# A change to a kernel

A Trainium2 kernel in Tile. Each change is traced through the code before it is run; then its result is given, and at the end why.

## The inputs

From the reference program:

~~~python
D_MODEL = 2048
BATCH = 1
SEQ = 256
DEPTH = 1
DEC_BATCH = 1
DEC_SEQ = 32
PAST_LEN = 128
CHUNK = 64
N_HEADS = 16
QK_NOPE = 128
QK_ROPE = 64
V_HEAD = 128
Q_LORA = 512
KV_LORA = 512
POOL_WINDOWS = (2, 4, 8, 16)
POOL_GROUPS = len(POOL_WINDOWS)
POOL_WIDTH = D_MODEL // 2
POOL_GC = POOL_WIDTH // POOL_GROUPS
POOL_HIST = max(POOL_WINDOWS) - 1
D_FF = 5632
N_BRANCH = 2
D_IN = POOL_WIDTH + Q_LORA + KV_LORA + QK_ROPE + N_BRANCH * D_MODEL
ROPE_THETA = 10000.0
EPS = 1e-6
Q_BLOCK = 128
SM_SCALE = (QK_NOPE + QK_ROPE) ** -0.5
NEG_INF = -1e30
kernel_name = 'hybrid_pool_mla_macaron_stream_step'
_first_inputs = setup_inputs
_narrow_inputs = setup_inputs
~~~

The reference program's inputs, by name, type and shape:

~~~text
x_prompt: float32 [1, 256, 2048]
x_sample: float32 [1, 32, 2048]
cache_ckv: float32 [1, 1, 128, 512]
cache_krope: float32 [1, 1, 128, 64]
state_pool: float32 [1, 1, 15, 1024]
g_ffn1: float32 [1, 2048]
w1_gate: float32 [1, 2048, 5632]
w1_up: float32 [1, 2048, 5632]
w1_down: float32 [1, 5632, 2048]
g_mix: float32 [1, 2048]
w_in: float32 [1, 2048, 6208]
g_q_lat: float32 [1, 512]
g_kv_lat: float32 [1, 512]
w_uq: float32 [1, 512, 16, 192]
w_uk: float32 [1, 512, 16, 128]
w_uv: float32 [1, 512, 16, 128]
w_o_attn: float32 [1, 2048, 2048]
w_pool: float32 [1, 4, 256, 256]
pool_scale: float32 [1, 1024]
w_pool_out: float32 [1, 1024, 2048]
w_out: float32 [1, 2048, 2048]
g_ffn2: float32 [1, 2048]
w2_gate: float32 [1, 2048, 5632]
w2_up: float32 [1, 2048, 5632]
w2_down: float32 [1, 5632, 2048]
g_final: float32 [2048]
~~~

## The kernel

This version passes the check below.

~~~python
from contextlib import ExitStack
import concourse.bass as bass
import concourse.tile as tile
from concourse import mybir
from concourse.masks import make_identity
from concourse._compat import with_exitstack
F32 = mybir.dt.float32
F32R = mybir.dt.float32r
AF = mybir.ActivationFunctionType
ALU = mybir.AluOpType
AX = mybir.AxisListType
P = 128
D = 2048
KD = D // P
SEQ = 256
DEC = 32
T = SEQ + DEC
PAST = 128
S = T + PAST
FF = 5632
KF = FF // P
HEADS = 16
NOPE = 128
ROPE = 64
LAT = 512
KL = LAT // P
WINDOWS = (2, 4, 8, 16)
HIST = 15
EPS = 1e-6
SCALE = (NOPE + ROPE) ** -0.5
CHUNKS = ((0, 11), (11, 22), (22, 33), (33, 44))
TB = T // 3
T_BUFS = 78
RAW_BUFS = 5
SPLIT_BUFS = 4
LOAD_AHEAD = 5
SPLIT_AHEAD = 2
PIECE = 512
WARM = 9
@with_exitstack
def kernel_body(ctx: ExitStack, tc: tile.TileContext, i, o):
    nc = tc.nc
    pe, dve, act, pool, sp = nc.tensor, nc.vector, nc.scalar, nc.gpsimd, nc.sync
    cst = ctx.enter_context(tc.tile_pool(name="cst", bufs=1))
    tp = ctx.enter_context(tc.tile_pool(name="tp", bufs=T_BUFS))
    wraw = ctx.enter_context(tc.tile_pool(name="wraw", bufs=RAW_BUFS))
    wsp = ctx.enter_context(tc.tile_pool(name="wsp", bufs=SPLIT_BUFS))
    sm = ctx.enter_context(tc.tile_pool(name="sm", bufs=4))
    b2 = ctx.enter_context(tc.tile_pool(name="b2", bufs=2))
    b3 = ctx.enter_context(tc.tile_pool(name="b3", bufs=3))
    b4 = ctx.enter_context(tc.tile_pool(name="b4", bufs=4))
    psa = ctx.enter_context(tc.tile_pool(name="psa", bufs=8, space=bass.MemoryType.PSUM))
    hspill = tc.dram_tile([KD, P, T], F32, name="hspill")
    def col(name, dt=F32):
        return tp.tile([P, T], dt, tag="t", name=name)
    def acc():
        return psa.tile([P, 512], F32, tag="acc", name="acc")
    def f(ap):
        return ap.bitcast(F32)
    steps = []
    due = []
    now = [0]
    queued = []
    piece = [None]
    packed = set()
    def step(fn, src=None, n=0, load=None, split=None):
        if src is not None and load is None and queued:
            load = queued.pop(0)
        steps.append((src, n, fn, load, split, piece[0]))
    def later(lag, fn):
        due.append((now[0] + lag, fn))
    def run():
        weighted = [k for k, s in enumerate(steps) if s[0] is not None]
        raws, splits = {}, {}
        at = [0, 0, 0]
        def load_to(n):
            while at[0] < min(n, len(weighted)):
                k = weighted[at[0]]
                src, m, _, extra, _, _ = steps[k]
                if extra is not None:
                    extra()
                raw = wraw.tile([P, 1024], F32, tag="raw", name="raw")
                (act if at[0] < 2 else sp).dma_start(out=raw[:, :m], in_=src)
                raws[k] = raw
                at[0] += 1
        def split_some(n, count):
            while at[1] < min(n, len(weighted)) and count:
                k = weighted[at[1]]
                m, extra = steps[k][1], steps[k][4]
                if k not in splits:
                    if extra is not None:
                        extra()
                    splits[k] = (wsp.tile([P, 1024], F32R, tag="whi", name="whi"),
                                 wsp.tile([P, 1024], F32R, tag="wlo", name="wlo"))
                    at[2] = 0
                c = slice(at[2], m if steps[k][5] is None else min(m, at[2] + steps[k][5]))
                if k in packed:
                    hi, raw = (w[:, c].rearrange("p (j c) -> p j c", c=P) for w in (splits[k][0], raws[k]))
                    split_into(hi[:, :, :64], hi[:, :, 64:], raw[:, :, :64])
                else:
                    split_into(splits[k][0][:, c], splits[k][1][:, c], raws[k][:, c])
                at[2] = c.stop
                count -= 1
                if c.stop == m:
                    raws.pop(k)
                    at[1] += 1
        done = 0
        load_to(LOAD_AHEAD)
        start()
        for k, (src, n, fn, _, _, late) in enumerate(steps):
            now[0] = k
            load_to(done + 1 + LOAD_AHEAD)
            split_some(done + 1, 99)
            if late is None:
                split_some(done + 1 + SPLIT_AHEAD, 99)
            if src is not None:
                fn(*splits.pop(k))
                done += 1
            else:
                fn()
            ready = [d for d in due if d[0] <= k]
            due[:] = [d for d in due if d[0] > k]
            for _, g in ready:
                g()
            if late is not None:
                split_some(done + SPLIT_AHEAD, 1 if src is None else 2)
        while due:
            ready = list(due)
            due.clear()
            for _, g in ready:
                g()
    def mac(out, hi, lo, wcol, xh, xl, first, last):
        c = slice(wcol, wcol + P)
        pe.matmul(out, hi[:, c], xh, start=first, stop=False)
        pe.matmul(out, hi[:, c], xl, start=False, stop=False)
        pe.matmul(out, lo[:, c], xh, start=False, stop=last)
    def linear(blocks, xs, post, lag=1, n=T):
        st = {}
        nk = sum(b[2] for b in blocks)
        def body(k0, kn, hi, lo):
            if "ps" not in st:
                st["ps"] = acc()
                st["n"] = 0
            xh, xl = xs()
            for j in range(kn):
                mac(st["ps"][:, :n], hi, lo, j * P, xh[k0 + j], xl[k0 + j], st["n"] == 0, st["n"] == nk - 1)
                st["n"] += 1
            if st["n"] == nk:
                later(lag, lambda: post(st["ps"]))
        for src, k0, kn in blocks:
            step(lambda hi, lo, k0=k0, kn=kn: body(k0, kn, hi, lo), src, kn * P)
    def halves(w, m):
        return [(w[m, 0], 0, 8), (w[m, 1], 8, 8)]
    def split_act(src, scale_col, name):
        hi, lo = col(name + "h", F32R), col(name + "l", F32R)
        act.activation(hi, src, AF.Copy, scale=scale_col)
        dve.scalar_tensor_tensor(out=lo, in0=src, scalar=scale_col, in1=f(hi), op0=ALU.mult, op1=ALU.subtract)
        return hi, lo
    def split_into(hi, lo, src):
        act.copy(hi, src)
        dve.tensor_tensor(out=lo, in0=src, in1=f(hi), op=ALU.subtract)
    def split_dve(src, name):
        hi, lo = col(name + "h", F32R), col(name + "l", F32R)
        dve.tensor_copy(hi, src)
        dve.tensor_tensor(out=lo, in0=src, in1=f(hi), op=ALU.subtract)
        return hi, lo
    def square_into(st, src, apart=False):
        sq = col("sq")
        act.activation(sq, src, AF.Square)
        if "ss" not in st:
            st["ss"] = [sq]
        elif apart:
            st["ss"].append(sq)
        else:
            dve.tensor_tensor(out=st["ss"][0], in0=st["ss"][0], in1=sq, op=ALU.add)
    def keep_warm(n):
        ps = acc()
        for _ in range(n):
            pe.matmul(ps[:, :P], ones, ones, start=True, stop=True)
    def norm_part(st, x, first, last, cols):
        if first:
            st["sum"] = acc()
        for j in range(3):
            pe.matmul(st["sum"][:TB, j : j + 1], x[:, cols[j]], ones[:, 0:1],
                      start=first and j == 0, stop=last and j == 2)
    def norm_sum(st, width, cols):
        for n in range(st.get("done", 0), len(st["ss"])):
            norm_part(st, st["ss"][n], n == 0, n == len(st["ss"]) - 1, cols)
        ps = st["sum"]
        v = sm.tile([TB, 3], F32, tag="v", name="v")
        dve.tensor_scalar(v, ps[:TB, 0:3], 1.0 / width, EPS, op0=ALU.mult, op1=ALU.add)
        r = sm.tile([TB, 3], F32, tag="r3", name="r3")
        pool.tensor_tensor(out=r, in0=v, in1=mhalf, op=ALU.pow)
        st["r3"] = r
    blocks3 = [slice(j * TB, (j + 1) * TB) for j in range(3)]
    every3 = [slice(j, T, 3) for j in range(3)]
    def norm_spread(st):
        ps = acc()
        for j, c in enumerate(blocks3):
            pe.matmul(ps[:, c], st["r3"][:, j : j + 1].to_broadcast([TB, P]), ident[:TB, :TB], start=True, stop=True)
        st["r"] = ps[:, :T]
    def norm(st, width, name, scale=1.0):
        norm_sum(st, width, every3)
        r = st["r3"]
        if scale != 1.0:
            pool.tensor_scalar_mul(out=r, in0=r, scalar1=scale)
        through = tc.dram_tile([TB, 3], F32, name=name)
        sp.dma_start(out=through, in_=r)
        st["r"] = col("r")
        sp.dma_start(out=st["r"], in_=through.rearrange("p j -> (p j)").unsqueeze(0).to_broadcast([P, T]))
    def rope_rows(hd):
        return slice(64 * (hd % 2), 64 * (hd % 2) + 64)
    ident = cst.tile([P, P], F32, name="ident")
    ones = cst.tile([P, P], F32, name="ones")
    mhalf = cst.tile([TB, 3], F32, name="mhalf")
    prompt_p = [[cst.tile([P, (b + 1) * P], F32, name=f"p{q}{b}") for b in range(2)] for q in range(2)]
    gains = {n: cst.tile([P, w], F32, name=n) for n, w in
             (("g1", KD), ("gm", KD), ("g2", KD), ("gf", KD), ("gq", KL), ("gkv", KL), ("psc", 8))}
    cosT = cst.tile([P, T], F32, name="cosT")
    sinT = cst.tile([P, T], F32, name="sinT")
    inv16 = cst.tile([P, 4, 16], F32, name="inv16")
    hist = cst.tile([P, 8, HIST], F32, name="hist")
    krz = [cst.tile([P, S], F32, name=f"krz{j}") for j in range(2)]
    krh = cst.tile([P, SEQ], F32R, name="krh")
    krl = [cst.tile([P, SEQ], F32R, name=f"krl{j}") for j in range(2)]
    ckvh = cst.tile([P, KL, S], F32R, name="ckvh")
    ckvl = cst.tile([P, KL, S], F32R, name="ckvl")
    ckvn = cst.tile([P, KL, P], F32R, name="ckvn")
    pfar = cst.tile([P, P], F32, name="pfar")
    pnew = cst.tile([P, P], F32, name="pnew")
    osam = cst.tile([P, P], F32, name="osam")
    h = {}
    x1, x2, x3 = ({}, {}), ({}, {}), ({}, {})
    n1, n2, n3, n4, nkv, nq = {}, {}, {}, {}, {}, {}
    def enter(k, src, gain, xs, st):
        xs[0][k], xs[1][k] = split_act(src, gain[:, k : k + 1], "x")
        square_into(st, src)
    def ffn(wg, wu, wd, xs, st, last, name, together=None):
        extra = [lambda: norm(st, D, name)]
        ahead = False
        for c, (f0, f1) in enumerate(CHUNKS):
            mid = ({}, {})
            sv = {}
            def post_g(ps, m, sv=sv):
                z = col("z")
                dve.tensor_tensor(out=z, in0=ps[:, :T], in1=st["r"], op=ALU.mult)
                sv[m] = col("s")
                act.activation(sv[m], z, AF.Silu)
            def post_u(ps, m, sv=sv, mid=mid):
                u = col("u")
                dve.tensor_tensor(out=u, in0=ps[:, :T], in1=st["r"], op=ALU.mult)
                g = col("g")
                dve.tensor_tensor(out=g, in0=u, in1=sv.pop(m), op=ALU.mult)
                mid[0][m], mid[1][m] = split_dve(g, "m")
            if together is not None and c == 0:
                f0 += 2
                together(post_g, post_u)
            for m in range(f0, f1):
                for w, post in ((wg, post_g), (wu, post_u)):
                    linear(halves(w, m), lambda: xs, lambda ps, m=m, post=post: post(ps, m),
                           lag=5 if extra else 3 if ahead else 1)
                    ahead = bool(extra)
                    if extra:
                        step(extra.pop())
            f0 = CHUNKS[c][0]
            for m in range(KD):
                blocks = []
                k = f0
                while k < f1:
                    n = min(6, f1 - k)
                    blocks.append((wd[m, :, k * P : (k + n) * P], k, n))
                    k += n
                def post_d(ps, m=m, fin=(c == len(CHUNKS) - 1)):
                    dve.scalar_tensor_tensor(out=h[m], in0=ps[:, :T], scalar=0.5, in1=h[m], op0=ALU.mult, op1=ALU.add)
                    if fin:
                        last(m)
                linear(blocks, lambda mid=mid: mid, post_d)
    def start():
        dve.memset(ones, 1.0)
        act.copy(pfar, ones)
        keep_warm(WARM)
        make_identity(nc, ident)
        dve.memset(mhalf, -0.5)
        for p in prompt_p:
            for b in range(2):
                dve.memset(p[b][0:64, b * P + 64 :], 0.0)
        for j in range(2):
            other = slice(64 - 64 * j, 128 - 64 * j)
            pool.memset(krz[j][other], 0.0)
            pool.memset(f(krl[j][other]), 0.0)
        pool.memset(pnew[64:], 0.0)
    def load_gains():
        for n in ("gm", "g2", "gf", "gq", "gkv", "psc"):
            sp.dma_start(out=gains[n], in_=i[n])
    def first_tiles(post_g, post_u):
        ps = []
        def load_x(k):
            if k == 0:
                sp.dma_start(out=gains["g1"], in_=i["g1"])
            h[k] = col("h")
            sp.dma_start(out=h[k], in_=i["x"][:, k, :])
        def split_x(k):
            g = gains["g1"][:, k : k + 1]
            if k:
                x1[0][k], x1[1][k] = split_act(h[k], g, "x")
                return
            hi, lo = x1[0][k], x1[1][k] = col("xh", F32R), col("xl", F32R)
            dve.tensor_scalar_mul(out=hi, in0=h[k], scalar1=g)
            dve.scalar_tensor_tensor(out=lo, in0=h[k], scalar=g, in1=f(hi), op0=ALU.mult, op1=ALU.subtract)
        def body(k, hi, lo):
            if k == 0:
                ps.extend(acc() for _ in range(4))
            c = [slice(j * P, j * P + P) for j in range(4)]
            xh, xl = x1[0][k], x1[1][k]
            if k < 2:
                for j in range(4):
                    pe.matmul(ps[j][:, :T], hi[:, c[j]], xh, start=k == 0, stop=False)
                    pe.matmul(ps[j][:, :T], hi[:, c[j]], xl, start=False, stop=False)
                for j in range(4):
                    pe.matmul(ps[j][:, :T], lo[:, c[j]], xh, start=False, stop=False)
            else:
                for j in range(4):
                    mac(ps[j][:, :T], hi, lo, j * P, xh, xl, False, k == KD - 1)
            square_into(n1, h[k])
            if k == KD - 1:
                for j, post in enumerate((post_g, post_g, post_u, post_u)):
                    later(7, lambda j=j, post=post: post(ps[j], j % 2))
        for k in range(KD):
            step(lambda hi, lo, k=k: body(k, hi, lo), i["ws"][k], 512, lambda k=k: load_x(k), lambda k=k: split_x(k))
        queued.append(load_gains)
        for t, n in ((cosT, "cos"), (sinT, "sin"), (inv16, "inv16"), (hist, "hist")):
            queued.append(lambda t=t, n=n: sp.dma_start(out=t, in_=i[n]))
        queued.append(lambda: [sp.dma_start(out=krz[j][rope_rows(j), T:], in_=i["krpast"][rope_rows(j)]) for j in range(2)])
    def to_mix(m):
        enter(m, h[m], gains["gm"], x2, n2)
        pool.dma_start(out=hspill[m], in_=h[m])
        del h[m]
    ffn(i["wg1"], i["wu1"], i["wd1"], x1, n1, to_mix, "r1", together=first_tiles)
    pooled = ({}, {})
    def past_latents():
        act.activation(ckvn[:, :, 2 * DEC :], ones[:, : 2 * DEC].unsqueeze(1).to_broadcast([P, KL, 2 * DEC]), AF.Copy, scale=0.0)
        for k in range(KL):
            c = b4.tile([P, PAST], F32, tag="kn", name="past")
            sp.dma_start(out=c, in_=i["ckvpast"][:, k, :])
            act.copy(ckvh[:, k, T:], c)
            dve.tensor_tensor(out=ckvl[:, k, T:], in0=c, in1=f(ckvh[:, k, T:]), op=ALU.subtract)
    def post_z(ps, j):
        g, w = j // 2, WINDOWS[j // 2]
        z = b4.tile([P, SEQ + DEC + 2 * HIST], F32, tag="kn", name="z")
        pool.memset(z[:, 0:HIST], 0.0)
        pool.tensor_copy(z[:, HIST + SEQ : 2 * HIST + SEQ], hist[:, j, :])
        parts = ((HIST, 0, SEQ), (2 * HIST + SEQ, SEQ, DEC))
        for a, t0, n in parts:
            dve.tensor_tensor(out=z[:, a : a + n], in0=ps[:, t0 : t0 + n], in1=n2["r"][:, t0 : t0 + n], op=ALU.mult)
        width = SEQ + DEC + 2 * HIST
        cur, k = z, 1
        while k < w:
            nxt = b3.tile([P, width], F32, tag="vs", name="win")
            lo = 2 * k - 1
            pool.tensor_tensor(out=nxt[:, lo:], in0=cur[:, lo:], in1=cur[:, lo - k : width - k], op=ALU.add)
            cur, k = nxt, 2 * k
        pool.dma_start(out=o["pool"][:, j, 0, :], in_=z[:, SEQ : SEQ + HIST])
        pool.dma_start(out=o["pool"][:, j, 1, :], in_=z[:, width - HIST :])
        def finish():
            pd = col("pd")
            dve.tensor_tensor(out=pd[:, 0:16], in0=cur[:, HIST : HIST + 16], in1=inv16[:, g, :], op=ALU.mult)
            dve.tensor_tensor(out=pd[:, 0:16], in0=pd[:, 0:16], in1=z[:, HIST : HIST + 16], op=ALU.subtract)
            for a, t0, n in ((HIST + 16, 16, SEQ - 16), parts[1]):
                dve.scalar_tensor_tensor(out=pd[:, t0 : t0 + n], in0=cur[:, a : a + n], scalar=1.0 / w,
                                         in1=z[:, a : a + n], op0=ALU.mult, op1=ALU.subtract)
            pooled[0][j], pooled[1][j] = split_dve(pd, "pl")
        later(3, finish)
    x2s = lambda: x2
    for j in range(8):
        linear(halves(i["wz"], j), x2s, lambda ps, j=j: post_z(ps, j), lag=5 if j == 0 else 3 if j == 1 else 1)
        if j == 0:
            step(lambda: norm(n2, D, "r2"))
    vkv, vq, ckvf = {}, {}, {}
    qlat = ({}, {})
    def post_kv(ps, k):
        vkv[k] = col("vkv")
        dve.tensor_tensor(out=vkv[k], in0=ps[:, :T], in1=n2["r"], op=ALU.mult)
        square_into(nkv, vkv[k])
    def post_q(ps, k):
        v = col("vq")
        dve.tensor_tensor(out=v, in0=ps[:, :T], in1=n2["r"], op=ALU.mult)
        square_into(nq, v)
        qlat[0][k], qlat[1][k] = split_act(v, gains["gq"][:, k : k + 1], "ql")
    def rope_swap(ps):
        sw = col("sw")
        for q in range(4):
            a, b = 32 * q, 32 * (q ^ 1)
            act.copy(sw[a : a + 32], ps[b : b + 32, :T])
        return sw
    def rope(ps, cs, out):
        rope_sum(ps, rope_swap(ps), cs, out)
    def rope_sum(ps, sw, cs, out):
        dve.tensor_tensor(out=out, in0=ps[:, :T], in1=cs[0], op=ALU.mult)
        dve.tensor_tensor(out=sw, in0=sw, in1=cs[1], op=ALU.mult)
        dve.tensor_tensor(out=out, in0=out, in1=sw, op=ALU.add)
    def angles(r):
        cs = (col("cr"), col("sr"))
        pool.tensor_tensor(out=cs[0], in0=cosT, in1=r, op=ALU.mult)
        pool.tensor_tensor(out=cs[1], in0=sinT, in1=r, op=ALU.mult)
        return cs
    def half_linear(blocks, xs, post):
        ps = []
        def body(k0, kn, hi):
            if not ps:
                ps.append(acc())
            xh, xl = xs()
            for j in range(kn):
                for n, x in enumerate((xh, xl)):
                    pe.matmul(ps[0][:, :T], hi[:, j * P : j * P + P], x[k0 + j], start=k0 + j + n == 0,
                              stop=k0 + j == KD - 1 and n == 1)
            if k0 + kn == KD:
                later(1, lambda: post(ps[0]))
        for src, k0, kn in blocks:
            packed.add(len(steps))
            step(lambda hi, lo, k0=k0, kn=kn: body(k0, kn, hi), src, kn * P)
    def post_kr(ps):
        k, v, s = col("krn"), col("krv"), col("krs")
        for a, b in ((0, 64), (64, 0)):
            act.copy(s[a : a + 64], ps[b : b + 64, :T])
        dve.tensor_tensor(out=v, in0=ps[:, :T], in1=s, op=ALU.add)
        cs = angles(n2["r"])
        def turn():
            sw = rope_swap(v)
            def keep():
                rope_sum(v, sw, cs, k)
                pool.dma_start(out=o["krope"], in_=k[0:64])
                def parts():
                    act.copy(krh, k[:, :SEQ])
                    for j in range(2):
                        rows = rope_rows(j)
                        act.copy(krz[j][rows, :T], k[rows])
                    def lows():
                        for j in range(2):
                            rows = rope_rows(j)
                            dve.tensor_tensor(out=krl[j][rows], in0=k[rows, :SEQ], in1=f(krh[rows]), op=ALU.subtract)
                    later(1, lows)
                later(1, parts)
            later(1, keep)
        later(1, turn)
    def make_ckv(k):
        c = col("ckvf")
        dve.scalar_tensor_tensor(out=c, in0=vkv[k], scalar=gains["gkv"][:, k : k + 1], in1=nkv["r"],
                                 op0=ALU.mult, op1=ALU.mult)
        split_into(ckvh[:, k, :T], ckvl[:, k, :T], c)
        pool.dma_start(out=o["ckv"][:, k, :], in_=c)
        act.copy(ckvn[:, k, 0:DEC], f(ckvh[:, k, SEQ:T]))
        act.copy(ckvn[:, k, DEC : 2 * DEC], f(ckvl[:, k, SEQ:T]))
    half_linear(halves(i["wkr"], 0), x2s, post_kr)
    for k in range(KL):
        linear(halves(i["wkv"], k), x2s, lambda ps, k=k: post_kv(ps, k))
    step(past_latents)
    for k in range(KL):
        linear(halves(i["wq"], k), x2s, lambda ps, k=k: post_q(ps, k))
        if k == 1:
            step(lambda: norm(nkv, LAT, "rkv"))
        if k == 2:
            step(lambda: [later(3 * k + 2, lambda k=k: make_ckv(k)) for k in range(KL)])
    mixed = ({}, {})
    def pool_mix(gg, hi, lo):
        prev = None
        for g2 in range(2):
            for mt in range(2):
                ps = acc()
                j = 4 * gg + 2 * g2 + mt
                for kt in range(2):
                    kk = 4 * gg + 2 * g2 + kt
                    mac(ps[:, :T], hi, lo, ((g2 * 2 + mt) * 2 + kt) * P, pooled[0][kk], pooled[1][kk], kt == 0, kt == 1)
                if prev:
                    mix_out(*prev)
                prev = (ps, j)
        later(1, lambda: mix_out(*prev))
    def mix_out(ps, j):
        mixed[0][j], mixed[1][j] = split_act(ps[:, :T], gains["psc"][:, j : j + 1], "mx")
    ga, sb, gate = {}, {}, {}
    qcs = []
    def post_gate(ps, to, m):
        z = col("zg")
        dve.tensor_tensor(out=z, in0=ps[:, :T], in1=n2["r"], op=ALU.mult)
        to[m] = col("sg")
        act.activation(to[m], z, AF.Sigmoid)
    def post_a(ps, m):
        ga[m] = col("ga")
        dve.tensor_tensor(out=ga[m], in0=ps[:, :T], in1=gate.pop(m), op=ALU.mult)
    for m in range(KD):
        linear(halves(i["wga"], m), x2s, lambda ps, m=m: post_gate(ps, gate, m))
        if m < 2:
            step(lambda hi, lo, m=m: pool_mix(m, hi, lo), i["wpool"][m], 1024)
            continue
        if m == 2:
            step(lambda: norm(nq, LAT, "rq", SCALE))
        for k in range(3) if m == 2 else (m,):
            linear([(i["wpo"][k], 0, 8)], lambda: mixed, lambda ps, k=k: post_a(ps, k))
            if m == 2 and k == 2:
                step(lambda: qcs.append(angles(nq["r"])))
    for m in range(KD):
        linear(halves(i["wgb"], m), x2s, lambda ps, m=m: post_gate(ps, sb, m))
    qn, qr, kn, vt, vs = {}, {}, {}, {}, {}
    qns, qrs, kns, pr, pts = {}, {}, {}, {}, {}
    oh = ({}, {})
    def q_rope(pair, hi, lo):
        ps = acc()
        for kt in range(KL):
            mac(ps[:, :T], hi, lo, kt * P, qlat[0][kt], qlat[1][kt], kt == 0, kt == KL - 1)
        def post():
            qr[pair] = col("qr")
            rope(ps, qcs[0], qr[pair])
            def split():
                qrs[pair] = b2.tile([P, 2, P], F32R, tag="qrs", name="qrs")
                for j, (a, b) in enumerate(((0, 64), (64, 0))):
                    split_into(qrs[pair][a : a + 64, j, :], qrs[pair][b : b + 64, j, :], qr[pair][a : a + 64, P:SEQ])
            later(1, split)
        later(1, post)
    def q_nope(pair, j, hi, lo):
        ps = acc()
        for kt in range(KL):
            mac(ps[:, :T], hi, lo, (j * KL + kt) * P, qlat[0][kt], qlat[1][kt], kt == 0, kt == KL - 1)
        def post():
            hd = 2 * pair + j
            qn[hd] = col("qn")
            dve.tensor_tensor(out=qn[hd], in0=ps[:, :T], in1=nq["r"], op=ALU.mult)
            def split():
                qns[hd] = b4.tile([P, 2, P], F32R, tag="qns", name="qns")
                split_into(qns[hd][:, 0, :], qns[hd][:, 1, :], qn[hd][:, P:SEQ])
            later(1, split)
        later(1, post)
    def k_nope(pair, j, hi, lo):
        ps = acc()
        for kt in range(KL):
            mac(ps[:, :S], hi, lo, (j * KL + kt) * P, ckvh[:, kt, :], ckvl[:, kt, :], kt == 0, kt == KL - 1)
        def post():
            hd = 2 * pair + j
            kn[hd] = b4.tile([P, S], F32, tag="kn", name="kn")
            act.copy(kn[hd], ps[:, :S])
            kns[hd] = b2.tile([P, 2, SEQ], F32R, tag="kns", name="kns")
            split_into(kns[hd][:, 0, :], kns[hd][:, 1, :], ps[:, :SEQ])
        later(1, post)
    def values(pair, s, hi, lo):
        if pair not in vt:
            vt[pair] = b2.tile([P, 2, 2 * P], F32, tag="v", name="v")
            vs[pair] = b3.tile([P, 2, 2 * P], F32, tag="vs", name="vs")
        ps = acc()
        for kt in range(KL):
            c = slice(kt * 256, (kt + 1) * 256)
            first, last = kt == 0, kt == KL - 1
            if s == 3:
                a = ckvn[:, kt, :]
                pe.matmul(ps[:, :256], a, hi[:, c], start=first, stop=False)
                pe.matmul(ps[:, :256], a, lo[:, c], start=False, stop=last)
            else:
                r0 = T if s == 2 else s * P
                a, b = ckvh[:, kt, r0 : r0 + P], ckvl[:, kt, r0 : r0 + P]
                pe.matmul(ps[:, :256], a, hi[:, c], start=first, stop=False)
                pe.matmul(ps[:, :256], b, hi[:, c], start=False, stop=False)
                pe.matmul(ps[:, :256], a, lo[:, c], start=False, stop=last)
        if s == 3:
            act.copy(vs[pair][:, 1, :], ps[:, :256])
        elif s == 2:
            dve.tensor_copy(vs[pair][:, 0, :], ps[:, :256])
        elif s:
            dve.tensor_copy(vt[pair][:, 1, :], ps[:, :256])
        else:
            act.copy(vt[pair][:, 0, :], ps[:, :256])
    def softmax(parts):
        n = len(parts)
        nb = sm.tile([P, 2], F32, tag="nb", name="nb")
        su = sm.tile([P, 2], F32, tag="su", name="su")
        rs = sm.tile([P, 2], F32, tag="rs", name="rs")
        seen = []
        for b, (p, s, low, high) in enumerate(parts):
            rows = ((0, P, low),) if low == high else ((0, 64, low), (64, P, high))
            seen += [(p[r0:r1, :nk], s[r0:r1, :nk], nb[r0:r1, b : b + 1], su[r0:r1, b : b + 1]) for r0, r1, nk in rows]
        for _, s, m, _ in seen:
            dve.tensor_reduce(out=m, in_=s, axis=AX.X, op=ALU.max, negate=True)
        for p, s, m, t in seen:
            act.activation(p, s, AF.Exp, bias=m, accum_out=t)
        def divide():
            dve.reciprocal(rs[:, :n], su[:, :n])
            for b, (p, _, _, _) in enumerate(parts):
                dve.tensor_scalar_mul(out=p, in0=p, scalar1=rs[:, b : b + 1])
        later(1, divide)
    def scores(hd):
        outs = (acc()[:, :P], acc()[:, : 2 * P])
        pe.matmul(outs[0], qn[hd][:, :P], kn[hd][:, :P], start=True, stop=False)
        pe.matmul(outs[0], qr[hd // 2][:, :P], krz[hd % 2][:, :P], start=False, stop=True)
        q, k, r = qns.pop(hd), kns.pop(hd), qrs[hd // 2]
        pe.matmul(outs[1], q[:, 0, :], k[:, 0, :], start=True, stop=False)
        pe.matmul(outs[1], q[:, 0, :], k[:, 1, :], start=False, stop=False)
        pe.matmul(outs[1], q[:, 1, :], k[:, 0, :], start=False, stop=False)
        pe.matmul(outs[1], r[:, hd % 2, :], krh, start=False, stop=False)
        pe.matmul(outs[1], r[:, hd % 2, :], krl[hd % 2], start=False, stop=True)
        p = prompt_p[hd % 2]
        softmax([(p[b], outs[b], b * P + 64, b * P + P) for b in range(2)])
        pr[hd] = p
    def transposes(hd):
        p0, p1 = pr.pop(hd)
        pt = acc()
        pe.transpose(out=pt[:, 0:P], in_=p0, identity=ident)
        pe.transpose(out=pt[:, P : 2 * P], in_=p1[:, 0:P], identity=ident)
        pe.transpose(out=pt[:, 2 * P : 3 * P], in_=p1[:, P:], identity=ident)
        pts[hd] = b2.tile([P, 3 * P], F32, tag="pts", name="pts")
        act.copy(pts[hd], pt[:, : 3 * P])
    def attend(hd):
        v = vt[hd // 2]
        c = slice((hd % 2) * P, (hd % 2) * P + P)
        pt = pts.pop(hd)
        ops = acc()
        pe.matmul(ops[:, 0:SEQ], v[:, 0, c], pt[:, :SEQ], start=True, stop=False)
        pe.matmul(ops[:, P:SEQ], v[:, 1, c], pt[:, SEQ:], start=False, stop=True)
        hi, lo = col("oh", F32R), col("ol", F32R)
        oh[0][hd], oh[1][hd] = hi, lo
        act.copy(hi[:, :SEQ], ops[:, :SEQ])
        dve.tensor_tensor(out=lo[:, :SEQ], in0=ops[:, :SEQ], in1=f(hi[:, :SEQ]), op=ALU.subtract)
    def quad(n):
        return [(slice(32 * j, 32 * j + 32), 4 * n + j) for j in range(4)]
    def scores4(n):
        ps = acc()
        out = ps[:, : S - SEQ]
        for r, hd in quad(n):
            pe.matmul(out[r], qn[hd][:, SEQ:T], kn[hd][:, SEQ:], start=True, stop=False)
        for r, hd in quad(n):
            pe.matmul(out[r], qr[hd // 2][:, SEQ:T], krz[hd % 2][:, SEQ:], start=False, stop=True)
        pr["new"] = b2.tile([P, S - SEQ], F32, tag="s", name="s")
        softmax([(pr["new"], out, S - SEQ, S - SEQ)])
    def transposes4():
        p = pr.pop("new")
        pt = acc()
        pe.transpose(out=pt[:, 0:P], in_=p[:, DEC:], identity=ident)
        pe.transpose(out=pt[0:DEC, P : 2 * P], in_=p[:, :DEC], identity=ident)
        act.copy(pfar, pt[:, 0:P])
        for a in (0, DEC):
            act.copy(pnew[a : a + DEC], pt[0:DEC, P : 2 * P])
    def attend4(n):
        ps = acc()
        for r, hd in quad(n):
            c = slice((hd % 2) * P, (hd % 2) * P + P)
            pe.matmul(ps[r, :P], pfar[:, r], vs[hd // 2][:, 0, c], start=True, stop=False)
        for r, hd in quad(n):
            c = slice((hd % 2) * P, (hd % 2) * P + P)
            pe.matmul(ps[r, :P], pnew[:, r], vs[hd // 2][:, 1, c], start=False, stop=True)
        act.copy(osam, ps[:, :P])
    def spread4(n):
        ps = acc()
        pe.transpose(out=ps[:, :P], in_=osam, identity=ident)
        for r, hd in quad(n):
            hi, lo = oh[0][hd][:, SEQ:T], oh[1][hd][:, SEQ:T]
            act.copy(hi, ps[:, r])
            dve.tensor_tensor(out=lo, in0=ps[:, r], in1=f(hi), op=ALU.subtract)
    NP = HEADS // 2
    held = {}
    units = {"r": q_rope, "k": k_nope, "q": q_nope, "v": values}
    sources = {"r": ("wuqr", 512), "k": ("wuk", 1024), "q": ("wuqn", 1024), "v": ("wuv", 1024)}
    def proj(pair, *parts):
        for what, *rest in parts:
            def body(*w, what=what, rest=rest):
                if w:
                    held[what] = w
                units[what](pair, *rest, *held[what])
            n, width = sources[what]
            if rest and rest[0]:
                step(body)
            else:
                step(body, i[n][pair], width)
    mg = ({}, {})
    bps = {}
    def post_b(ps, m):
        t = col("tb")
        dve.tensor_tensor(out=t, in0=ps[:, :T], in1=sb.pop(m), op=ALU.mult)
        dve.tensor_tensor(out=t, in0=t, in1=ga.pop(m), op=ALU.add)
        mg[0][m], mg[1][m] = split_dve(t, "mg")
    def wo_part(m, half, q):
        def body(*w):
            if w:
                held[m, half] = w
            if half == q == 0:
                bps[m] = acc()
            for j in range(4 * q, 4 * q + 4):
                k = 8 * half + j
                mac(bps[m][:, :T], *held[m, half], j * P, oh[0][k], oh[1][k], k == 0, k == 15)
            if half == q == 1:
                later(1, lambda: post_b(bps.pop(m), m))
        if q:
            step(body)
        else:
            step(body, i["wo"][m, half], 1024)
    def wo_parts(*parts):
        for m, half, q in parts:
            wo_part(m, half, q)
    AHEAD = (((("r",), ("q", 0)), (("q", 1), ("v", 0), ("v", 1))),
             ((("k", 0), ("k", 1)), (("v", 2), ("v", 3))))
    FILL = ((((0, 0, 0),), ((0, 0, 1),)), (((1, 0, 0), (1, 0, 1)), ((2, 0, 0), (2, 0, 1))))
    def fill(hd, n):
        if hd // 2 + 1 < NP:
            proj(hd // 2 + 1, *AHEAD[hd % 2][n])
        else:
            wo_parts(*FILL[hd % 2][n])
    piece[0] = PIECE
    proj(0, ("r",), ("q", 0), ("q", 1), ("k", 0), ("k", 1), ("v", 0), ("v", 1), ("v", 2), ("v", 3))
    for hd in range(HEADS + 1):
        old, four = hd - 1, hd and hd % 4 == 0
        if hd:
            step(lambda old=old: transposes(old))
        if four:
            step(transposes4)
        if hd < HEADS:
            step(lambda hd=hd: scores(hd))
            if hd % 4 == 3:
                step(lambda hd=hd: scores4(hd // 4))
            fill(hd, 0)
            if hd > 4 and hd % 4 == 1:
                step(lambda hd=hd: spread4(hd // 4 - 1))
        else:
            wo_parts((3, 0, 0), (3, 0, 1))
        if hd:
            step(lambda old=old: attend(old))
        if four:
            step(lambda old=old: attend4(old // 4))
        if hd < HEADS:
            fill(hd, 1)
        else:
            wo_parts((0, 1, 0))
            step(lambda old=old: spread4(old // 4))
    wo_parts((1, 1, 0), (0, 1, 1), (1, 1, 1))
    piece[0] = None
    hre = {}
    def reload(m):
        hre[m] = col("hre")
        sp.dma_start(out=hre[m], in_=hspill[m])
    for m in range(KD):
        wo_parts(*((m, half, q) for half in range(m < 4, 2 if m > 1 else 0) for q in range(2)))
        if m >= 8:
            step(lambda m=m: [reload(2 * (m - 8)), reload(2 * (m - 8) + 1)])
    def post_out(ps, m):
        h[m] = hre[m]
        dve.tensor_tensor(out=h[m], in0=ps[:, :T], in1=h[m], op=ALU.add)
        enter(m, h[m], gains["g2"], x3, n3)
    for m in range(KD):
        linear(halves(i["wout"], m), lambda: mg, lambda ps, m=m: post_out(ps, m))
    def to_end(m):
        square_into(n4, h[m], apart=m == KD - 1)
        if m == KD - 2:
            norm_part(n4, n4["ss"][0], True, False, blocks3)
            n4["done"] = 1
        act.activation(h[m], h[m], AF.Copy, scale=gains["gf"][:, m : m + 1])
    ffn(i["wg2"], i["wu2"], i["wd2"], x3, n3, to_end, "r3")
    def finish():
        keep_warm(4)
        norm_sum(n4, D, blocks3)
        keep_warm(4)
        norm_spread(n4)
        m = 0
        for k, n in enumerate((1, 1, 2, 2, 3, 3, 3, 1)):
            y = wraw.tile([P, 1024], F32, tag="raw", name="y")
            for q in range(n):
                dve.tensor_tensor(out=y[:, q * T : (q + 1) * T], in0=h[m + q], in1=n4["r"], op=ALU.mult)
            (act if k % 2 else sp).dma_start(out=o["y"][:, m : m + n, :], in_=y[:, : n * T])
            m += n
    step(lambda: None)
    step(lambda: None)
    step(finish)
    with tc.manual_schedule():
        run()
def _blocks(w):
    k, m = w.shape
    return w.reshape(k // 1024, 8, 128, m // 128, 128).transpose(3, 0, 2, 1, 4).reshape(m // 128, k // 1024, 128, 1024)
def _rows(w):
    k, m = w.shape
    return w.reshape(k // 128, 128, m // 128, 128).transpose(2, 1, 0, 3).reshape(m // 128, 128, k)
def _cols(g):
    return g.reshape(-1, 128).T
def _layout(np, a):
    a = {k: np.asarray(v) for k, v in a.items()}
    x = np.concatenate([a["x_prompt"][0], a["x_sample"][0]], axis=0)
    out = {"x": x.T.reshape(KD, 128, T).transpose(1, 0, 2)}
    for n in (1, 2):
        out[f"wg{n}"] = _blocks(a[f"w{n}_gate"][0])
        out[f"wu{n}"] = _blocks(a[f"w{n}_up"][0])
        out[f"wd{n}"] = _rows(a[f"w{n}_down"][0])
    out["ws"] = np.concatenate([a["w1_gate"][0][:, :256], a["w1_up"][0][:, :256]], axis=1).reshape(KD, 128, 512)
    w = a["w_in"][0]
    out["wz"] = _blocks(w[:, 0:1024])
    out["wq"] = _blocks(w[:, 1024:1536])
    out["wkv"] = _blocks(w[:, 1536:2048])
    kr = w[:, 2048:2112]
    out["wkr"] = _blocks(np.concatenate([kr, kr], axis=1))
    out["wga"] = _blocks(w[:, 2112:4160])
    out["wgb"] = _blocks(w[:, 4160:6208])
    def pairs(u):
        return u.reshape(4, 128, 8, 2, 128).transpose(2, 1, 3, 0, 4).reshape(8, 128, 1024)
    uq = a["w_uq"][0]
    out["wuqn"] = pairs(uq[:, :, :NOPE])
    out["wuqr"] = uq[:, :, NOPE:].reshape(4, 128, 8, 128).transpose(2, 1, 0, 3).reshape(8, 128, 512)
    out["wuk"] = pairs(a["w_uk"][0])
    out["wuv"] = a["w_uv"][0].reshape(4, 128, 8, 256).transpose(2, 1, 0, 3).reshape(8, 128, 1024)
    out["wpool"] = a["w_pool"][0].reshape(2, 2, 2, 128, 2, 128).transpose(0, 3, 1, 4, 2, 5).reshape(2, 128, 1024)
    out["wpo"] = _rows(a["w_pool_out"][0])
    out["wo"] = _blocks(a["w_o_attn"][0])
    out["wout"] = _blocks(a["w_out"][0])
    for n, g in (("g1", "g_ffn1"), ("gm", "g_mix"), ("g2", "g_ffn2"), ("gq", "g_q_lat"), ("gkv", "g_kv_lat"),
                 ("psc", "pool_scale")):
        out[n] = _cols(a[g][0])
    out["gf"] = _cols(a["g_final"])
    out["hist"] = a["state_pool"][0, 0].T.reshape(8, 128, HIST).transpose(1, 0, 2)
    out["ckvpast"] = a["cache_ckv"][0, 0].T.reshape(KL, 128, PAST).transpose(1, 0, 2)
    out["krpast"] = np.tile(a["cache_krope"][0, 0].T, (2, 1))
    half = ROPE // 2
    inv = np.float32(10000.0) ** (-np.arange(half, dtype=np.float32) * np.float32(2.0) / np.float32(ROPE))
    pos = np.concatenate([np.arange(SEQ), PAST + np.arange(DEC)]).astype(np.float32)
    ang = (pos[:, None] * inv[None, :]).T
    out["cos"] = np.tile(np.cos(ang), (4, 1))
    out["sin"] = np.tile(np.concatenate([-np.sin(ang), np.sin(ang)]), (2, 1))
    cnt = np.minimum(np.arange(16)[None, :] + 1, np.array(WINDOWS)[:, None]).astype(np.float32)
    out["inv16"] = np.broadcast_to(np.float32(1.0) / cnt, (128, 4, 16))
    return {k: np.ascontiguousarray(v, dtype=np.float32) for k, v in out.items()}
_OUTS = {"y": (128, KD, T), "ckv": (128, KL, T), "krope": (64, T), "pool": (128, 8, 2, HIST)}
def kernel(**inputs):
    import numpy as np
    import concourse.bacc as bacc
    from concourse.bass_utils import run_bass_kernel_spmd
    nc = bacc.Bacc("TRN2", target_bir_lowering=False, num_devices=1)
    arrays = _layout(np, inputs)
    i = {n: nc.dram_tensor(f"in_{n}", a.shape, F32, kind="ExternalInput").ap() for n, a in arrays.items()}
    o = {n: nc.dram_tensor(f"out_{n}", s, F32, kind="ExternalOutput").ap() for n, s in _OUTS.items()}
    with tile.TileContext(nc) as tc:
        kernel_body(tc, i, o)
    r = run_bass_kernel_spmd(nc, [{f"in_{n}": a for n, a in arrays.items()}], core_ids=[0]).results[0]
    def rows(name, width):
        v = r[f"out_{name}"]
        return v.transpose(2, 1, 0).reshape(T, width)
    y, ckv, kr = rows("y", D), rows("ckv", LAT), r["out_krope"].T
    pl = r["out_pool"].transpose(2, 3, 1, 0).reshape(2, HIST, 1024)
    return (
        y[None, :SEQ], y[None, SEQ:],
        ckv[None, None, :SEQ], kr[None, None, :SEQ], pl[None, 0:1],
        ckv[None, None, SEQ:], kr[None, None, SEQ:], pl[None, 1:2],
    )
~~~

## The check

Each version is built for the chip and then run in the instruction-level simulator with its race detector on. The run must end, and the outputs must be finite and agree with the reference within bounds. A version can fail by a data race, a semaphore race, a deadlock, NaN or inf, wrong values, a read of memory that it has not written, or a refusal by the build. The simulator fills memory that was never written with NaN and refuses most reads of bytes that still belong to an earlier tile. Tile gives a tile its slot at its first write; tiles of one tag take their slots in the order in which the code first writes them, while other ready work may be reordered; a deadlock over slots is found when the kernel is built.

## Change 1, to the kernel above

~~~diff
--- before.py
+++ after.py
@@ -31,9 +31,9 @@
 CHUNKS = ((0, 11), (11, 22), (22, 33), (33, 44))
 TB = T // 3
 T_BUFS = 78
-RAW_BUFS = 5
+RAW_BUFS = 4
 SPLIT_BUFS = 4
-LOAD_AHEAD = 5
+LOAD_AHEAD = 4
 SPLIT_AHEAD = 2
 PIECE = 512
 WARM = 9
@@ -225,9 +225,11 @@
     krl = [cst.tile([P, SEQ], F32R, name=f"krl{j}") for j in range(2)]
     ckvh = cst.tile([P, KL, S], F32R, name="ckvh")
     ckvl = cst.tile([P, KL, S], F32R, name="ckvl")
-    ckvn = cst.tile([P, KL, P], F32R, name="ckvn")
+    cfar = cst.tile([P, LAT], F32, name="cfar")
+    cnew = cst.tile([DEC, LAT], F32, name="cnew")
+    olt = cst.tile([P, KL, P], F32, name="olt")
     pfar = cst.tile([P, P], F32, name="pfar")
-    pnew = cst.tile([P, P], F32, name="pnew")
+    pnew = cst.tile([DEC, P], F32, name="pnew")
     osam = cst.tile([P, P], F32, name="osam")
     h = {}
     x1, x2, x3 = ({}, {}), ({}, {}), ({}, {})
@@ -288,7 +290,6 @@
             other = slice(64 - 64 * j, 128 - 64 * j)
             pool.memset(krz[j][other], 0.0)
             pool.memset(f(krl[j][other]), 0.0)
-        pool.memset(pnew[64:], 0.0)
     def load_gains():
         for n in ("gm", "g2", "gf", "gq", "gkv", "psc"):
             sp.dma_start(out=gains[n], in_=i[n])
@@ -337,13 +338,14 @@
         del h[m]
     ffn(i["wg1"], i["wu1"], i["wd1"], x1, n1, to_mix, "r1", together=first_tiles)
     pooled = ({}, {})
+    past = {}
     def past_latents():
-        act.activation(ckvn[:, :, 2 * DEC :], ones[:, : 2 * DEC].unsqueeze(1).to_broadcast([P, KL, 2 * DEC]), AF.Copy, scale=0.0)
         for k in range(KL):
             c = b4.tile([P, PAST], F32, tag="kn", name="past")
             sp.dma_start(out=c, in_=i["ckvpast"][:, k, :])
             act.copy(ckvh[:, k, T:], c)
             dve.tensor_tensor(out=ckvl[:, k, T:], in0=c, in1=f(ckvh[:, k, T:]), op=ALU.subtract)
+            past[k] = c
     def post_z(ps, j):
         g, w = j // 2, WINDOWS[j // 2]
         z = b4.tile([P, SEQ + DEC + 2 * HIST], F32, tag="kn", name="z")
@@ -448,8 +450,12 @@
                                  op0=ALU.mult, op1=ALU.mult)
         split_into(ckvh[:, k, :T], ckvl[:, k, :T], c)
         pool.dma_start(out=o["ckv"][:, k, :], in_=c)
-        act.copy(ckvn[:, k, 0:DEC], f(ckvh[:, k, SEQ:T]))
-        act.copy(ckvn[:, k, DEC : 2 * DEC], f(ckvl[:, k, SEQ:T]))
+        act.copy(olt[:, k, :DEC], c[:, SEQ:T])
+    def by_key(to, rows, part):
+        ps = acc()
+        for k in range(KL):
+            pe.transpose(out=ps[:rows, k * P : (k + 1) * P], in_=part(k), identity=ident)
+        act.copy(to, ps[:rows, :LAT])
     half_linear(halves(i["wkr"], 0), x2s, post_kr)
     for k in range(KL):
         linear(halves(i["wkv"], k), x2s, lambda ps, k=k: post_kv(ps, k))
@@ -499,7 +505,11 @@
                 step(lambda: qcs.append(angles(nq["r"])))
     for m in range(KD):
         linear(halves(i["wgb"], m), x2s, lambda ps, m=m: post_gate(ps, sb, m))
-    qn, qr, kn, vt, vs = {}, {}, {}, {}, {}
+        if m == 0:
+            step(lambda: by_key(cfar, P, past.pop))
+        if m == 1:
+            step(lambda: by_key(cnew, DEC, lambda k: olt[:, k, :DEC]))
+    qn, qr, kn, vt, wv = {}, {}, {}, {}, {}
     qns, qrs, kns, pr, pts = {}, {}, {}, {}, {}
     oh = ({}, {})
     def q_rope(pair, hi, lo):
@@ -542,26 +552,14 @@
     def values(pair, s, hi, lo):
         if pair not in vt:
             vt[pair] = b2.tile([P, 2, 2 * P], F32, tag="v", name="v")
-            vs[pair] = b3.tile([P, 2, 2 * P], F32, tag="vs", name="vs")
         ps = acc()
         for kt in range(KL):
             c = slice(kt * 256, (kt + 1) * 256)
-            first, last = kt == 0, kt == KL - 1
-            if s == 3:
-                a = ckvn[:, kt, :]
-                pe.matmul(ps[:, :256], a, hi[:, c], start=first, stop=False)
-                pe.matmul(ps[:, :256], a, lo[:, c], start=False, stop=last)
-            else:
-                r0 = T if s == 2 else s * P
-                a, b = ckvh[:, kt, r0 : r0 + P], ckvl[:, kt, r0 : r0 + P]
-                pe.matmul(ps[:, :256], a, hi[:, c], start=first, stop=False)
-                pe.matmul(ps[:, :256], b, hi[:, c], start=False, stop=False)
-                pe.matmul(ps[:, :256], a, lo[:, c], start=False, stop=last)
-        if s == 3:
-            act.copy(vs[pair][:, 1, :], ps[:, :256])
-        elif s == 2:
-            dve.tensor_copy(vs[pair][:, 0, :], ps[:, :256])
-        elif s:
+            a, b = ckvh[:, kt, s * P : s * P + P], ckvl[:, kt, s * P : s * P + P]
+            pe.matmul(ps[:, :256], a, hi[:, c], start=kt == 0, stop=False)
+            pe.matmul(ps[:, :256], b, hi[:, c], start=False, stop=False)
+            pe.matmul(ps[:, :256], a, lo[:, c], start=False, stop=kt == KL - 1)
+        if s:
             dve.tensor_copy(vt[pair][:, 1, :], ps[:, :256])
         else:
             act.copy(vt[pair][:, 0, :], ps[:, :256])
@@ -632,16 +630,29 @@
         pe.transpose(out=pt[:, 0:P], in_=p[:, DEC:], identity=ident)
         pe.transpose(out=pt[0:DEC, P : 2 * P], in_=p[:, :DEC], identity=ident)
         act.copy(pfar, pt[:, 0:P])
-        for a in (0, DEC):
-            act.copy(pnew[a : a + DEC], pt[0:DEC, P : 2 * P])
+        act.copy(pnew, pt[0:DEC, P : 2 * P])
+    def weights4(n):
+        for pair in (2 * n, 2 * n + 1):
+            wv[pair] = b2.tile([P, KL, 2 * P], F32, tag="wv", name="wv")
+            sp.dma_start(out=wv[pair], in_=i["wuv"][pair].rearrange("p (k c) -> p k c", k=KL))
+    def latent4():
+        ps = acc()
+        pe.matmul(ps[:, :LAT], pfar, cfar, start=True, stop=False)
+        pe.matmul(ps[:, :LAT], pnew, cnew, start=False, stop=True)
+        for j, t in enumerate((cosT, sinT)):
+            dve.tensor_copy(t[:, : 2 * P], ps[:, 2 * j * P : 2 * (j + 1) * P])
+    def turn4():
+        ps = acc()
+        for k in range(KL):
+            pe.transpose(out=ps[:, k * P : (k + 1) * P], in_=(cosT, sinT)[k // 2][:, k % 2 * P : k % 2 * P + P],
+                         identity=ident)
+        act.copy(olt, ps[:, :LAT].rearrange("p (k c) -> p k c", k=KL))
     def attend4(n):
         ps = acc()
-        for r, hd in quad(n):
-            c = slice((hd % 2) * P, (hd % 2) * P + P)
-            pe.matmul(ps[r, :P], pfar[:, r], vs[hd // 2][:, 0, c], start=True, stop=False)
-        for r, hd in quad(n):
-            c = slice((hd % 2) * P, (hd % 2) * P + P)
-            pe.matmul(ps[r, :P], pnew[:, r], vs[hd // 2][:, 1, c], start=False, stop=True)
+        for k in range(KL):
+            for r, hd in quad(n):
+                c = slice((hd % 2) * P, (hd % 2) * P + P)
+                pe.matmul(ps[r, :P], olt[:, k, r], wv[hd // 2][:, k, c], start=k == 0, stop=k == KL - 1)
         act.copy(osam, ps[:, :P])
     def spread4(n):
         ps = acc()
@@ -690,8 +701,7 @@
     def wo_parts(*parts):
         for m, half, q in parts:
             wo_part(m, half, q)
-    AHEAD = (((("r",), ("q", 0)), (("q", 1), ("v", 0), ("v", 1))),
-             ((("k", 0), ("k", 1)), (("v", 2), ("v", 3))))
+    AHEAD = (((("r",), ("q", 0)), (("q", 1), ("v", 0))), ((("v", 1), ("k", 0)), (("k", 1),)))
     FILL = ((((0, 0, 0),), ((0, 0, 1),)), (((1, 0, 0), (1, 0, 1)), ((2, 0, 0), (2, 0, 1))))
     def fill(hd, n):
         if hd // 2 + 1 < NP:
@@ -699,32 +709,40 @@
         else:
             wo_parts(*FILL[hd % 2][n])
     piece[0] = PIECE
-    proj(0, ("r",), ("q", 0), ("q", 1), ("k", 0), ("k", 1), ("v", 0), ("v", 1), ("v", 2), ("v", 3))
+    proj(0, ("r",), ("q", 0), ("q", 1), ("k", 0), ("k", 1), ("v", 0), ("v", 1))
     for hd in range(HEADS + 1):
-        old, four = hd - 1, hd and hd % 4 == 0
+        old, four, n = hd - 1, hd and hd % 4 == 0, hd // 4 - 1
         if hd:
             step(lambda old=old: transposes(old))
         if four:
             step(transposes4)
+        if hd > 4 and hd % 4 == 1:
+            step(turn4)
         if hd < HEADS:
             step(lambda hd=hd: scores(hd))
             if hd % 4 == 3:
-                step(lambda hd=hd: scores4(hd // 4))
+                step(lambda hd=hd: (scores4(hd // 4), weights4(hd // 4)))
             fill(hd, 0)
-            if hd > 4 and hd % 4 == 1:
-                step(lambda hd=hd: spread4(hd // 4 - 1))
+            if hd > 4 and hd % 4 == 2:
+                step(lambda n=n: spread4(n))
         else:
-            wo_parts((3, 0, 0), (3, 0, 1))
+            wo_parts((3, 0, 0))
+            step(latent4)
+            wo_parts((3, 0, 1))
+            step(turn4)
         if hd:
             step(lambda old=old: attend(old))
-        if four:
-            step(lambda old=old: attend4(old // 4))
+        if four and hd < HEADS:
+            step(latent4)
+        if hd > 4 and hd % 4 == 1:
+            step(lambda n=n: attend4(n))
         if hd < HEADS:
             fill(hd, 1)
-        else:
-            wo_parts((0, 1, 0))
-            step(lambda old=old: spread4(old // 4))
-    wo_parts((1, 1, 0), (0, 1, 1), (1, 1, 1))
+    wo_parts((0, 1, 0))
+    step(lambda: attend4(3))
+    wo_parts((1, 1, 0))
+    step(lambda: spread4(3))
+    wo_parts((0, 1, 1), (1, 1, 1))
     piece[0] = None
     hre = {}
     def reload(m):
@@ -754,7 +772,7 @@
         norm_spread(n4)
         m = 0
         for k, n in enumerate((1, 1, 2, 2, 3, 3, 3, 1)):
-            y = wraw.tile([P, 1024], F32, tag="raw", name="y")
+            y = f(wsp.tile([P, 1024], F32R, tag=("whi", "wlo")[k % 2], name="y"))
             for q in range(n):
                 dve.tensor_tensor(out=y[:, q * T : (q + 1) * T], in0=h[m + q], in1=n4["r"], op=ALU.mult)
             (act if k % 2 else sp).dma_start(out=o["y"][:, m : m + n, :], in_=y[:, : n * T])
~~~

### Trace

**Step 1. The diff in its order.**
- `RAW_BUFS` and `LOAD_AHEAD` go from 5 to 4: tag `raw`, and the SP load order.
- `ckvn` goes; `cfar` [128,512], `cnew` [32,512] and `olt` [128,4,128] come; `pnew` shrinks to 32 partitions and its memset goes.
- `past_latents` keeps its tiles (tag `kn`) in `past`; `make_ckv` copies 32 columns to `olt`.
- `by_key` is new: four transposes into one `acc` bank, at `wgb` m = 0 and m = 1.
- `values` loses s = 2 and 3; tag `vs` keeps only `win`.
- `transposes4` writes `pnew` once; `weights4` adds tag `wv` in `b2`; `latent4` overwrites `cosT`/`sinT`; `turn4` fills `olt`; `attend4` runs over k.
- `AHEAD` and the head loop are reordered; `y` moves to tags `whi`/`wlo`.

**Step 2. Does SBUF still hold it?** Bytes per partition:
- `tp`: 78·1152 = 89856. `wraw`: 4·4096 = 16384. `wsp`: 8·4096 = 32768. `sm`: five tags·4·32 = 640.
- `b2`: 2·(1024+2048+2048+1536+640+4096) = 22784. `b3`: 3·1280 = 3840. `b4`: 4·(1664+1024) = 10752.
- `cst`: ident, ones, mhalf 1056; prompt_p 3072; gains 352; cos/sin 2304; inv16 and hist 736; krz 3328; krh and krl 3072; ckvh and ckvl 13312; cfar, cnew, olt 6144; pfar, pnew, osam 1536; together 34912.

The total is 211936. The Trainium skill's SBUF page gives about 208 KiB usable, so about 900 bytes remain. Any reserve of the builder's own is not printed. It fits, narrowly.

**Step 3. Can four raw slots lock the SP queue?** `load_to(4)` fills slots with loads 0 to 3. At step 0 `load_to(5)` queues load 4, which needs the split of raw 0, coded just after. That split needs `h[0]` and raw 0, whose DMAs were queued earlier. In general load d+4 waits for split d, which `split_some(done + 1, 99)` emits at the latest in that same step. What precedes split d on ScalarE or VectorE was coded before load d+4 and needs only earlier SP transfers. At the end the weighted list runs out and nothing more is loaded. No cycle arises.

**Step 4. Do the `past` tiles survive until `by_key`?** Tag `kn` has four slots. The eight `z` tiles come before; `past_latents` writes exactly four; the next `kn` writer is `k_nope`, in `proj(0, ...)`, after all of `wgb`. `by_key(cfar, P, past.pop)` at m = 0 reads them in between. Each [128,128] tile becomes `ps[:, k*128:(k+1)*128]`, so `cfar` is keys by latents, 2 KiB, one bank.

For `cnew`, `olt[:, k, :DEC]` is written by `make_ckv`, due at lags 2, 5, 8 and 11 from the wq k = 2 step; wq 3 and 32 or more `wga` steps follow before `wgb`. The source [128,32] gives `ps[:32, ...]`. Every byte is written before its read.

**Step 5. Is the new algebra the same?** The softmax tile has 160 columns: 32 new keys, then 128 past. `pfar` takes columns 32 on and `pnew` the first 32, matching `cfar` and `cnew`. `latent4` accumulates [128 rows, 512] with contraction 128 and then 32, all F32, with 512 columns inside one bank. The copies split it at 256 into `cosT` and `sinT`. `turn4` picks k = 0: `cosT[0:128]`, k = 1: `cosT[128:256]`, k = 3: `sinT[128:256]`; `k % 2 * P` groups as (k % 2)·P. `olt[:, k, r]` is then latent by query row. `wuv` is laid out per pair as [128, 4, 256], so the rearrange and the slice `c` give head `hd`. The product (PC)W equals P(CW), and the operands are unrounded F32.

**Step 6. Are `cosT` and `sinT` free?** Their readers are `angles(n2["r"])` in `post_kr` and `angles(nq["r"])` in the `wga` phase. `q_rope` reads `qcs[0]`, separate `col` tiles. The first overwrite is at hd = 4, and Tile orders it after the earlier GpSimd reads.

**Step 7. PSUM groups in `attend4`.** Four groups are interleaved over k in one bank. Does one `start` clear another's bits? The Trainium skill's PSUM page states that clearing covers the bank times the quadrants written; `r` spans partitions 32j to 32j+31, so each group has its own quadrant. Each is 128 columns wide and starts at k = 0 only. `act.copy(osam, ps[:, :P])` reads all 128 written rows.

**Step 8. The head loop.**
- hd = 3: `scores4(0)` then `weights4(0)`, two `wv` slots.
- hd = 4: `transposes4`, later `latent4`.
- hd = 5: `turn4`, `attend4(0)` with n = 5//4 − 1 = 0.
- hd = 6: `spread4(0)`.
- hd = 7: `weights4(1)` waits for `attend4(0)`, already coded; no loop through SP.
- hd = 13 and 14: n = 2.
- hd = 16: `latent4`, `turn4`, then after the loop `attend4(3)` and `spread4(3)`.

Part (0,1,0) reads heads 8 to 11, served by `spread4(2)` at hd = 14. Parts (0,1,1) and (1,1,1) read 12 to 15 and come after `spread4(3)`. FILL parts read heads 0 to 7, complete at hd = 10. Each reader follows its writer.

**Step 9. `AHEAD` and slots.** For pair p+1, v0 is coded at hd = 2p after `attend(2p-1)`, the last reader of the `v` slot taken. v1 reuses `held["v"]` in the next head with no weighted step between; v plus two splits ahead is three of four `whi` slots. k0 and k1 come at hd = 2p+1 after `scores(2p+1)` has popped both `kns`. When 2p+1 is 3 mod 4, `scores4` precedes the fill, so the four `kn` tiles have been read. k1's post is due one step on, before `scores(2p+3)`.

Near the end `bps` holds four of eight `acc` slots; `latent4`, `turn4` and `attend4` each take one and evacuate it in the same step.

**Step 10. Small operands.** `y` is a bitcast F32 view of F32R tiles, four per tag, at most 864 of 1024 columns; DMA and VectorE accept it and no matmul reads it. `pnew` is fully written by [32,128], so the dropped memset leaves no unwritten rows. No name `vs[...]` or `ckvn` remains in use.

**Step 11. Weighing.** No fault was followed to a failure. The riskiest access is the reuse of `olt`, `cosT` and `sinT`, closed by `qcs.append(angles(nq["r"]))` before the heads and by `by_key(cnew, ...)` before the first `turn4`. The about 900 spare bytes of SBUF are the remaining doubt. The forecast is that it passes.

Verdict before the run: it passes the check (chance of passing: 87 in 100).

### Result

The version passed the check.

## Why change 1 passed

A near version deadlocked:

~~~text
DeadlockException: Deadlock detected!
Tile sg_11926 (needed by I-11927, InstActivation from kernel.py::491) is waiting for a slot of tag 't' of pool 'tp' (bufs=75); all of that tag's slots are held by ckvf_10706, ckvf_10827, ckvf_10947, ckvf_11040, cr_11146, ga_11105, ga_11138, ga_11150, ga_11273, ga_11371, ga_11469, ga_11567, ga_11665, ga_11763, ga_11861, mxh_10801, mxh_10812, mxh_10823, mxh_10867, mxh_10921, mxh_10932, mxh_10943, mxh_10987, mxl_10802, mxl_10813, mxl_10824, mxl_10868, mxl_10922, mxl_10933, mxl_10944, mxl_10988, qlh_10520, qlh_10577, qlh_10647, qlh_10747, qll_10521, qll_10578, qll_10648, qll_10748, r_11038, r_9485 [cut]
[cut]
~~~

From that version to this one (the hunks that bear on the fault; 4 others are left out):

~~~diff
--- before.py
+++ after.py
@@ -31,8 +31,8 @@
 CHUNKS = ((0, 11), (11, 22), (22, 33), (33, 44))
 TB = T // 3
-T_BUFS = 75
-RAW_BUFS = 5
+T_BUFS = 78
+RAW_BUFS = 4
 SPLIT_BUFS = 4
-LOAD_AHEAD = 5
+LOAD_AHEAD = 4
 SPLIT_AHEAD = 2
 PIECE = 512
@@ -451,5 +451,5 @@
         split_into(ckvh[:, k, :T], ckvl[:, k, :T], c)
         pool.dma_start(out=o["ckv"][:, k, :], in_=c)
-        ckvf[k] = c
+        act.copy(olt[:, k, :DEC], c[:, SEQ:T])
     def by_key(to, rows, part):
         ps = acc()
@@ -509,5 +509,5 @@
             step(lambda: by_key(cfar, P, past.pop))
         if m == 1:
-            step(lambda: by_key(cnew, DEC, lambda k: ckvf.pop(k)[:, SEQ:T]))
+            step(lambda: by_key(cnew, DEC, lambda k: olt[:, k, :DEC]))
     qn, qr, kn, vt, wv = {}, {}, {}, {}, {}
     qns, qrs, kns, pr, pts = {}, {}, {}, {}, {}
~~~

The easiest place to break is tag `t`. `make_ckv` creates `c = col("ckvf")`, and `by_key(cnew, ...)` reads those columns only at `wgb` m = 1, after all of `wga`. Here `act.copy(olt[:, k, :DEC], c[:, SEQ:T])` moves the 32 columns into `cst`, so each `ckvf` slot is released once its copy, split and output DMA are done.

The near version wrote `ckvf[k] = c` and popped it in `by_key`. Its message lists all four `ckvf` tiles as held, with `sg_11926` waiting. That tile is likely the sigmoid output of `post_gate` for m = 10, since ten `ga` tiles are listed. The list is cut, but the code completes it: 32 tiles of `x2`, 8 `ql`, 16 `mx`, 2 `r`, 2 angles, 4 `ckvf`, 10 `ga` and 1 `zg` make 75, exactly its `bufs`. The slots free only in code further on, so the build stops and no program exists.

At m = 14 the passing version needs 60 + 14 `ga` + `zg` + `sg` = 76 of 78; at m = 15 the last `wpo` step, the last reader of the 16 `mx` tiles, is coded before `post_gate` runs. Holding the `ckvf` tiles would need 80, and 75 slots would not hold 76 (both not run). The message shows that the tiles of tag `t` share its `bufs` slots; that tiles of one tag are first written in code order comes from the check's text.

The trace in hindsight. The trace never counted the live tiles of tag `t`; Step 2 counts only its bytes, so the margin of the `wga` phase, 76 of 78, went unexamined. Step 4 came nearest, following `olt` from `make_ckv` to `by_key`, but did not ask what the copy releases. Step 3 is false in "needs only earlier SP transfers": raw loads 0 and 1 go out on `act`, by `(act if at[0] < 2 else sp)`. Its finding of no cycle stands.

The recounted SBUF total is 211936, leaving about 900 bytes of about 208 KiB. The result settles that the build accepts it, and that reusing `olt`, `cosT` and `sinT` is sound in the simulator. It settles nothing about a chip run.

To carry over. When a change moves a read of a pooled tile to a later phase, count the tag's live tiles at the peak of every phase up to that read against `bufs`; a small copy into a persistent tile can release the slot.
